# A change to a kernel

A Trainium2 kernel in Tile. Each change is traced through the code before it is run; then its result is given, and at the end why.

## The inputs

From the reference program:

~~~python
D_MODEL = 1024
BATCH = 1
SEQ = 1024
DEPTH = 2
N_MIXERS = 2
N_A_LAYERS = (DEPTH + 1) // 2
N_B_LAYERS = DEPTH // 2
CHUNK = 128
GATE_WIDTH = D_MODEL
GATE_GROUPS = 8
GATE_GROUP_DIM = GATE_WIDTH // GATE_GROUPS
WINDOW_DILATIONS = ((128, 1), (512, 4), (2048, 16))
N_DIL_GROUPS = len(WINDOW_DILATIONS)
ATT_HEADS = 8
HEAD_DIM = 64
ATT_WIDTH = ATT_HEADS * HEAD_DIM
N_BUCKETS = 32
MAX_EXACT = N_BUCKETS // 2
REL_MAX_DISTANCE = max(w for w, _ in WINDOW_DILATIONS)
D_FF = 4 * D_MODEL
EPS = 1e-6
NEG_INF = -1e30
kernel_name = "interleaved_gmlp_dilated_attention_trunk"
_drawn_inputs = setup_inputs
def setup_inputs(seed: int = 0) -> dict:
    key = jax.random.key(seed)
    ks = jax.random.split(key, 16)
    f32 = jnp.float32
    nrm = lambda k, shape, s: jax.random.normal(k, shape, f32) * s
    qkv_cols = 3 * N_DIL_GROUPS * ATT_HEADS * HEAD_DIM
    return {
        "x": jax.random.normal(ks[0], (BATCH, SEQ, D_MODEL), f32),
        "mix_norm_g": 1.0 + nrm(ks[1], (DEPTH, D_MODEL), 0.05),
        "mlp_norm_g": 1.0 + nrm(ks[2], (DEPTH, D_MODEL), 0.05),
        "final_norm_g": 1.0 + nrm(ks[3], (D_MODEL,), 0.05),
        "a_w_in": nrm(ks[4], (N_A_LAYERS, D_MODEL, 2 * GATE_WIDTH), D_MODEL ** -0.5),
        "a_ln_g": 1.0 + nrm(ks[5], (N_A_LAYERS, GATE_WIDTH), 0.05),
        "a_ln_b": nrm(ks[6], (N_A_LAYERS, GATE_WIDTH), 0.02),
        "a_w_s": nrm(ks[7], (N_A_LAYERS, GATE_GROUPS, CHUNK, CHUNK), CHUNK ** -0.5),
        "a_b_s": 1.0 + nrm(ks[8], (N_A_LAYERS, GATE_GROUPS, CHUNK), 0.1),
        "a_w_out": nrm(ks[9], (N_A_LAYERS, GATE_WIDTH, D_MODEL), GATE_WIDTH ** -0.5),
        "b_w_qkv": nrm(ks[10], (N_B_LAYERS, D_MODEL, qkv_cols), D_MODEL ** -0.5),
        "b_w_out": nrm(ks[11], (N_B_LAYERS, ATT_WIDTH, D_MODEL), ATT_WIDTH ** -0.5),
        "rel_bias": nrm(ks[12], (N_BUCKETS, N_DIL_GROUPS * ATT_HEADS), 0.5),
        "w_up": nrm(ks[13], (DEPTH, D_MODEL, D_FF), D_MODEL ** -0.5),
        "w_down": nrm(ks[14], (DEPTH, D_FF, D_MODEL), D_FF ** -0.5),
    }
def setup_inputs(seed=0):
    import zlib
    import numpy as np
    out = dict(_drawn_inputs(seed))
    spreads = {}
    factors = {'a_ln_g': 2.7, 'a_ln_b': 6.621}
    for name, (base, spread) in spreads.items():
        noise = np.random.default_rng([zlib.crc32(name.encode()), seed]).standard_normal(out[name].shape)
        drawn = base * np.exp(spread * noise) if base else spread * noise
        out[name] = __import__('jax').numpy.asarray(drawn.astype(out[name].dtype))
    for name, factor in factors.items():
        out[name] = (out[name] * factor).astype(out[name].dtype)
    return out
~~~

## The kernel

This version passes the check below. Parts that the changes do not touch are left out, as marked.

~~~python
from contextlib import ExitStack, nullcontext
import numpy as np
import concourse.bass as bass
import concourse.tile as tile
from concourse import mybir
from concourse._compat import with_exitstack
from concourse.masks import make_identity
F32 = mybir.dt.float32
F32R = mybir.dt.float32r
AF = mybir.ActivationFunctionType
ALU = mybir.AluOpType
PSUM = bass.MemoryType.PSUM
DRAM = bass.MemoryType.DRAM
P = 128
D = 1024
S = 1024
HALF = 512
KT = D // P
# ... lines 19 to 23 left out
def half(s):
    return slice(s * HALF, (s + 1) * HALF)
def blk(b, n=1):
    return slice(b * P, (b + n) * P)
class Event:
    def __init__(self):
        self.t = None
class Flow:
    def __init__(self):
        self.t, self.side = 0.0, []
    def add(self, gen, after=0.0):
        self.side.append([gen, (None, self.t + after)])
# ... lines 36 to 48 left out
    def pump(self):
        while True:
            for s in self.side:
                at = self.ready(s)
                if at is not None and at <= self.t:
                    self.step(s)
                    break
            else:
                return
# ... lines 58 to 60 left out
    def until(self, there):
        while not there():
            at = [a for a in (self.ready(s) for s in self.side) if a is not None]
            self.t = max(self.t, min(at))
            self.pump()
    def drain(self):
        while self.side:
            at = [a for a in (self.ready(s) for s in self.side) if a is not None]
            self.t = max(self.t, min(at))
            self.pump()
ORDER = (1, 2, 0)
COL = 0.422
TRANSPOSE = 115.0
PRIO = 60
WARM = 11
MMB = 3
LAT = dict(sum=2600.0, rms=2600.0, tile=1600.0, gate=8500.0, soft=4200.0, turn=3800.0, fe=1300.0, v=2000.0, qk=2700.0, merge=2600.0, out=700.0, fex=3.0, ve=1600.0, vd=6000.0)
@with_exitstack
def trunk(ctx: ExitStack, tc: tile.TileContext, xT, w_u, w_v, w_o, w_s, b_s, w_qkv, w_vt, w_bo, rel,
          w_up, w_dn, w_dl, vecs, onehot, outT):
# ... lines 81 to 90 stand in the diff
    ctx.enter_context(tc.manual_schedule(engines={mybir.EngineType.PE}))
    def temp():
        return tpool.tile([P, HALF], F32, tag="t", name="t")
    def spare():
        return tpool.tile([P, HALF], F32, tag="b", name="b", bufs=2)
    def rtemp():
        return tpool.tile([P, HALF], F32R, tag="t", name="tr")
    def slot(shape=(P, S), dtype=F32, name="s"):
# ... lines 99 to 105 stand in the diff
            return self
        def both(self):
            return self.hi, self.lo
    def pair(name="y"):
        return Pair(slot((P, 2, HALF), F32R, name))
    def wpair(name="wp"):
        return Pair(wpool.tile([P, 2, HALF], F32R, tag="w", name=name))
    def raw():
        return tpool.tile([P, HALF], F32, tag="r", name="r", bufs=4)
    def load(src, t=None):
        src, n = src if isinstance(src, list) else [src], 0
        t = raw() if t is None else t
        for x in src:
            nc.sync.dma_start(t[:, n:n + x.shape[1]], x)
            n += x.shape[1]
        return t[:, 0:n]
    def mm_bank():
        return psm.tile([P, HALF], F32, tag="mm", name="mm")
    def at_bank():
        return psa.tile([P, HALF], F32, tag="at", name="at")
    def matmul(out, lhsT, rhs, passes=1, **kw):
        nc.tensor.matmul(out, lhsT, rhs, **kw)
        n = 1
        for d in rhs.shape[1:]:
            n *= d
        flow.pe(max(n, 64) * COL * passes)
    def transpose(out, src):
        nc.tensor.transpose(out, src, ident)
        flow.pe(TRANSPOSE)
    vec = const.tile([P, 7, KT], F32, name="vec")
    nc.scalar.dma_start(vec, vecs)
    ident = const.tile([P, P], F32, name="ident")
    make_identity(nc, ident)
    ones = const.tile([P, P], F32, name="ones")
    nc.vector.memset(ones, 1.0)
    scalars = small.tile([P, 2], F32, name="scalars", bufs=1)
# ... lines 142 to 159 stand in the diff
        n = len(cols)
        for k in range(n) if ks is None else ks:
            c = cols[k]
            flow.until(lambda: len(x) > k)
            matmul(bank, hi[:, c], x[k][0], start=(k == 0), stop=False)
            matmul(bank, hi[:, c], x[k][1], start=False, stop=False)
            matmul(bank, lo[:, c], x[k][0], start=False, stop=(k == n - 1))
            flow.pump()
    KCOLS = [blk(k) for k in range(KT)]
    roots = []
    def rsqrt(src, scale, out=None):
        n = src.shape[1]
        sd = small.tile([P, n], F32, tag="sd", name="sd")
        roots.append(nc.scalar.activation(sd, src, AF.Sqrt, bias=eps, scale=scale).ins)
        v = small.tile([P, n], F32, tag="rv", name="rv")
        nc.vector.tensor_scalar(v, src, scale, EPS, op0=ALU.mult, op1=ALU.add)
        r = small.tile([P, n], F32, tag="rr", name="rr")
        nc.vector.reciprocal(r, sd)
        a = small.tile([P, n], F32, tag="ra", name="ra")
# ... lines 179 to 183 left out
    class Square:
# ... lines 185 to 187 left out
        def add(self, k):
            sq = temp()[:, 0:self.n]
            nc.scalar.activation(sq, h[k][:, self.cols], AF.Square)
            if k == 0:
                self.acc = sq
                self.parts = [sq]
            elif k < KT - 1:
                nc.gpsimd.tensor_tensor(self.acc, self.acc, sq, op=ALU.add)
            elif self.n < HALF:
                self.parts.append(sq)
            else:
                nc.vector.tensor_tensor(self.acc, self.acc, sq, op=ALU.add)
        def rms(self, out=None):
            ps = at_bank()
# ... lines 202 to 213 left out
    def normed(sq, gi, out):
# ... lines 215 to 217 left out
        for k in range(KT):
            t = temp()
            nc.vector.scalar_tensor_tensor(t, h[k][:, sq.cols], vec[:, gi, k:k + 1], pb, op0=ALU.mult, op1=ALU.mult)
            hi, lo = pair().both()
# ... lines 222 to 224 left out
    def start_norm(sq, gi):
        out = []
        flow.add(normed(sq, gi, out), LAT["sum"])
        return out
    def add_h(o, cols, ps):
        x = h[o][:, cols]
        nc.vector.tensor_tensor(x, x, ps, op=ALU.add)
    def both(w, cols, ys, out):
        for s in range(2):
            b = mm_bank()
            mm(b, w, cols, ys[s])
            out(s, b)
    SEVEN = (1, 5, 7, 6, 2, 3, 4)
    def three(bank, w, c, x, start, stop, own=slice(0, HALF), **kw):
        matmul(bank, w.hi[:, c], x.hi[:, own], start=start, stop=False, **kw)
        matmul(bank, w.hi[:, c], x.lo[:, own], start=False, stop=False, **kw)
        matmul(bank, w.lo[:, c], x.hi[:, own], start=False, stop=stop, **kw)
    def product(bank, w, xs, more=False):
        for k, x in enumerate(xs):
            three(bank, w, blk(k), x, not more and k == 0, k == len(xs) - 1, skip_group_check=True)
            flow.pump()
    class Weights:
        def __init__(self, src, own=None, place=None):
# ... lines 248 to 252 left out
        def split(self, p, src):
            self.w[p] = self.place().split(src)
        def steps(self):
            r, tt = self.r, nc.gpsimd.tensor_tensor
# ... lines 257 to 259 left out
            tt(r[1, 0], r[1, 0], r[1, 1], op=ALU.add)
            tt(r[1, 1], r[1, 0], r[0, 0], op=ALU.subtract)
            yield
            self.split(1, r[0, 0])
            tt(r[0, 0], r[0, 1], r[1, 1], op=ALU.subtract)
            yield
            for p, src in ((5, r[1, 0]), (7, r3), (6, r[1, 1]), (2, r[0, 1]), (3, r[0, 0])):
                self.split(p, src)
                yield
    def ahead(w):
        it = w.steps() if w else iter(())
        return lambda: next(it, None)
    def plain(layer, q):
        w = {}
        for j in range(2):
            for i in range(2):
                w[i, j] = wpair().split(load(w_up[layer, q, i, j]))
        return w
    class Terms:
        def __init__(self):
            self.blocks = {(j, s): [] for j in range(2) for s in range(2)}
            self.t = {1: self.blocks[0, 0], 2: self.blocks[1, 0], 3: self.blocks[1, 1], 4: [], 5: [], 6: [], 7: []}
            self.kept = []
        def first(self, sq, gi):
            r = sq.rms()
            yield LAT["rms"]
            pb = spread(r)
            for k in range(KT):
                if k < 4:
                    self.kept.append(slot((P, 2, HALF), F32, "keep"))
                y = self.kept[k % 4][:, k // 4, :]
                nc.vector.scalar_tensor_tensor(y, h[k][:, sq.cols], vec[:, gi, k:k + 1], pb, op0=ALU.mult, op1=ALU.mult)
                x = pair().split(y)
                yield LAT["tile"]
                self.blocks[k // 4, 0].append(x)
        def second(self, sq, gi):
            r = sq.rms()
            yield LAT["rms"]
            pb = spread(r)
            tt = nc.vector.tensor_tensor
            for k in range(4):
                y, x, (y0, y1) = [], [], (self.kept[k][:, j, :] for j in range(2))
                for j in range(2):
                    o = 4 * j + k
                    t = raw()
                    nc.vector.scalar_tensor_tensor(t, h[o][:, sq.cols], vec[:, gi, o:o + 1], pb, op0=ALU.mult, op1=ALU.mult)
                    y.append(t)
                    x.append(pair().split(t))
                t1, t2 = spare(), spare()
                tt(t1, y[0], y0, op=ALU.subtract)
                tt(t2, y[1], t1, op=ALU.subtract)
                nc.gpsimd.tensor_tensor(y0, y[1], y[0], op=ALU.subtract)
                nc.gpsimd.tensor_tensor(y1, y1, t2, op=ALU.subtract)
                yield 2 * LAT["tile"]
                for j in range(2):
# ... lines 315 to 324 stand in the diff
            nc.gpsimd.tensor_copy(t4, self.kept[3][:, 1, :])
            return lambda: self.t[4].append(pair("t4").split(t4))
    def start_terms(sq, s, gi, terms):
        flow.add((terms.second if s else terms.first)(sq, gi), LAT["sum"])
    vg = {}
    wsh = slot((P, 8, P), F32R, "wsh")
    wsl = slot((P, 8, P), F32R, "wsl")
    rb = slot((P, 8, P), F32, "rb")
    rsb = slot(name="rsb")
    rs = const.tile([P, 8], F32, name="rs")
    ys = [[], []]
    sq = [Square(half(0)), Square(half(1))]
    def load_x(s, k):
        nc.sync.dma_start(h[k][:, half(s)], xT[k * P:(k + 1) * P, half(s)])
    def scaled(s, k):
        x, g = h[k][:, half(s)], vec[:, 0, k:k + 1]
        hi, lo = pair().both()
# ... lines 342 to 345 left out
        nc.vector.scalar_tensor_tensor(lo, x, g, hi.bitcast(F32), op0=ALU.mult, op1=ALU.subtract)
# ... lines 347 to 359 left out
    def gate_weights():
# ... lines 361 to 367 left out
        for i in range(2):
            ps = at_bank()
# ... lines 370 to 378 left out
    def spatial():
        for n in range(8):
# ... lines 381 to 389 left out
            for i in range(2):
                t, hi, lo = temp(), rtemp(), rtemp()
# ... lines 392 to 396 left out
            for i in range(2):
                hi, lo = parts[i]
                ps = at_bank()
# ... lines 400 to 420 left out
    for gi, chunks in enumerate(((0, 1, 2), (3, 4, 5), (6, 7))):
        banks = {}
# ... lines 423 to 470 left out
    def u_split(s):
        out = []
        for m in range(8):
            hi, lo = pair().both()
# ... lines 475 to 489 left out
    sq = [Square(half(0)), Square(half(1))]
    terms = Terms()
    for tiles in ((0, 1), (2,), (3,), (4, 5, 6, 7)):
        w = [weight(w_o[m]) for m in tiles]
        for s in range(2):
# ... lines 495 to 499 left out
            if tiles[-1] == 7:
                start_terms(sq[s], s, 1, terms)
                if s == 0:
                    first = [plain(0, q) for q in range(2)]
    hidden = {}
    def hidden_tile(k, what):
        if (k, what) not in hidden:
            hidden[k, what] = dram.tile([P, HALF], F32, tag=f"hid{k}_{what}", name=f"hid{k}_{what}", bufs=1)
        return hidden[k, what]
    def kept(k, terms):
        for what, t in terms.items():
            nc.sync.dma_start(hidden_tile(k, what), t)
    def squared(t, src=None):
        nc.scalar.activation(t, t if src is None else src, AF.Relu)
        nc.scalar.activation(t, t, AF.Square)
    def hidden_terms(q, c11, c21, c12, c22, t2, store=True):
        t3 = spare()
        nc.vector.tensor_tensor(t3, c22, c12, op=ALU.subtract)
        nc.vector.tensor_tensor(c12, c12, c11, op=ALU.subtract)
        if store:
            kept(q, {1: c11, 3: c22, 7: t3, 5: c12})
        nc.vector.tensor_tensor(t2, c22, c12, op=ALU.subtract)
        t4 = spare()
        nc.vector.tensor_tensor(t4, c21, t2, op=ALU.subtract)
# ... lines 524 to 530 stand in the diff
        c = {}
        def held_terms(q):
            hidden_terms(q, c[q, 0, 0], c[q, 1, 0], c[q, 0, 1], c[q, 1, 1], c[q, 0, 0])
        for s in range(2):
            banks = [at_bank() if (n < 2) == (s == 1) else mm_bank() for n in range(4)]
            if s == 0:
                banks = [mm_bank() if n < 3 else at_bank() for n in range(4)]
            order = [(j, k) for j in range(2) for k in range(4)] if s == 0 else [(j, k) for k in range(4) for j in range(2)]
            for n, (j, k) in enumerate(order):
                xs = x.blocks[j, s]
                flow.until(lambda: len(xs) > k)
                for b, (q, i) in zip(banks, tiles):
                    three(b, first[q][i, j], blk(k), xs[k], n == 0, n == 7)
                    flow.pump()
            for b, (q, i) in zip(banks, tiles):
                c[q, i, s] = temp()
                with tc.high_priority(offset=PRIO):
# ... lines 548 to 555 left out
        for q in range(2, 16):
            down = Down(layer) if q == 15 else None
            wn = down.weights(0) if down else up_weights(q + 1)
            more = ahead(wn)
# ... lines 560 to 605 left out
            product(a, w[2], x.t[2], True)
            more()
            c11 = temp()
            squared(c11, a)
            product(d, w[3], x.t[3], True)
            more()
            c12 = temp()
            nc.vector.tensor_tensor(c12, u, d, op=ALU.add)
            squared(c12)
            product(e, w[4], x.t[4], True)
            more()
            c21 = temp()
# ... lines 618 to 620 left out
                hidden_terms(q, c11, c21, c12, c22, u)
            elif q == 14:
                held = hidden_terms(q, c11, c21, c12, c22, u, False)
            else:
# ... lines 625 to 631 stand in the diff
            self.order = [14, *range(14)]
            self.x = {k: {} for k in self.order}
            self.u = {}
            self.todo = [(t % 4, range(max(0, t - 3), min(t, 14) + 1)) for t in range(18)]
        def weights(self, t, **kw):
            a, ks = self.todo[t]
            runs = []
            for k in (self.order[i] for i in ks):
                if runs and k == runs[-1][1]:
                    runs[-1][1] += 1
                else:
                    runs.append([k, k + 1])
            return Weights(lambda i, j: [w_dn[self.layer, a, i, j][:, lo * P:hi * P] for lo, hi in runs], **kw)
        def take(self, k, src, which):
            for p in which:
                self.x[k][p] = pair("hx").split(src[p])
        def early(self, which):
            src = {}
            for n, p in enumerate(which):
# ... lines 651 to 658 left out
        def run(self, w):
            for t, (a, ks) in enumerate(self.todo):
                hs = {(i, s): h[a + 4 * i][:, half(s)] for i in range(2) for s in range(2)}
                wn = None
                if t < 17:
                    wn = self.weights(t + 1, **(dict(own=temp, place=pair) if t == 16 else {}))
                more = ahead(wn)
# ... lines 666 to 668 left out
                def add(i, s, src, engine=nc.vector):
                    return engine.tensor_tensor(hs[i, s], hs[i, s], src, op=ALU.add).ins
# ... lines 671 to 695 left out
                b = at_bank()
                product(b, w[6], xs(6))
                then(nc.vector.tensor_tensor(self.u[a], self.u[a], b, op=ALU.add).ins, 6)
                product(a_, w[2], xs(2), True)
                then(add(0, 0, a_), 2)
                product(d, w[3], xs(3), True)
# ... lines 702 to 705 left out
                product(e, w[4], xs(4), True)
# ... lines 707 to 709 left out
                w = wn
        def ends(self, s):
            if s == 0:
                self.xe = {}
# ... lines 714 to 720 stand in the diff
                sq = Square(cols)
                for o in range(8):
                    b = mm_bank()
                    for j in range(2):
# ... lines 725 to 730 stand in the diff
    nc.vector.memset(tab[32:33, :], NEG)
    nc.scalar.dma_start(tab[0:32, :], rel)
    bvec = dram.tile([8, 3, VEC], F32, name="bvec", bufs=1)
    def bias_rows():
        for g in range(3):
            oh = temp()
            nc.scalar.dma_start(oh[0:33, 0:VEC], onehot[:, g, :])
            yield 12000
            ps = at_bank()
            matmul(ps[0:8, 0:VEC], tab[:, 8 * g:8 * g + 8], oh[0:33, 0:VEC], passes=4, start=True, stop=True)
            bv = temp()
            nc.vector.tensor_copy(bv[0:8, 0:VEC], ps[0:8, 0:VEC])
            nc.sync.dma_start(bvec[:, g, :], bv[0:8, 0:VEC])
# ... lines 744 to 756 stand in the diff
        w = 2 * P if g < 2 else P
        if g < 2:
            nc.sync.dma_start(rev.rearrange("p (a b) -> p a b", a=2),
                              bass.AP(tensor=bvec.tensor, offset=off, ap=[[1, P], [3 * VEC, 2], [1, 2 * P]]))
        else:
            nc.vector.memset(rev[:, 0:2 * P], NEG)
            for r in range(2):
                nc.sync.dma_start(
                    rev[64 * r:64 * r + 64, 0:2 * P].rearrange("p (a b) -> p a b", a=2)[:, :, 64 - 64 * r:128 - 64 * r],
                    bass.AP(tensor=bvec.tensor, offset=off + 64, ap=[[1, 64], [3 * VEC, 2], [1, 64]]))
        t = spare().rearrange("p (a b) -> p a b", a=2)
        src = rev[:, 0:2 * w]
        nc.vector.tensor_copy(t[:, :, 0:w], bass.AP(tensor=src.tensor, offset=src.offset + w - 1,
                                                    ap=[list(src.ap[0]), [w, 2], [-1, w]]))
        return t
    def permuted(t, s, g):
        d = DIL[g]
        if g == 0:
            return t[:, half(s)]
        n = HALF // d
        return t.rearrange("p (r q) -> p q r", r=d)[:, s * n:(s + 1) * n, :]
    def own(t, g):
        return t if g == 0 else t.rearrange("p (q r) -> p q r", r=DIL[g])
    units = [(hp, g) for hp in range(4) for g in ORDER]
    NU = len(units)
    class Unit:
        pass
    U = []
# ... lines 785 to 824 stand in the diff
            yield U[i - 1].pv, 0
        u.V = [slot((P, 4, 4, 64), F32R, "V") for _ in range(2)]
        src = vd[i // 4][:, i % 4]
        for e in range(2):
            t = u.V[e].bitcast(F32).rearrange("p b a c -> p b (a c)")
            if u.g == 0:
                nc.sync.dma_start(t, src.rearrange("(e b p) a c -> e p b (a c)", e=2, p=P)[e])
            elif u.g == 1:
                nc.sync.dma_start(t, src.rearrange("(e p b) a c -> e p b (a c)", e=2, p=P)[e])
            else:
                x = src.rearrange("(q e b r) a c -> e r q b (a c)", q=64, e=2, b=4)
# ... lines 836 to 909 stand in the diff
        elif g == 1:
            keys = [(2 * j, 1), (2 * j, 2)]
        else:
            keys = [(2 * j - 1, 2) if j else (0, 1), (2 * j, 2)]
        at = [0, keys[0][1] * P]
        return keys, at, at[1] + keys[1][1] * P
    def scores(u, j):
        keys, at, width = geometry(u.g, j)
        sb = [at_bank(), at_bank()]
        for i in range(2):
            kc = blk(*keys[i])
            c = slice(at[i], at[i] + keys[i][1] * P)
            for a, b in ((0, 0), (0, 1), (1, 0)):
                for hd in range(2):
                    r = slice(64 * hd, 64 * hd + 64)
                    matmul(sb[hd][:, c], u.q[a][r, blk(2 * j + i)], u.k[b][r, kc],
                           start=(a == 0 and b == 0), stop=(a == 1))
        ps = []
        for hd in range(2):
# ... lines 929 to 939 left out
    def turned(u, j, ps, last=False):
        _, _, width = geometry(u.g, j)
        out = []
        for p in ps:
            pt = at_bank()
# ... lines 945 to 951 left out
    def values(u, j, pts):
        keys, at, _ = geometry(u.g, j)
        parts = {}
        for i in range(2):
            for x in range(keys[i][1]):
                parts.setdefault(keys[i][0] + x, []).append((at[i] + x * P, i * P))
        pv = at_bank()
        for hd in range(2):
            lst = list(parts.items())
            for n, (kb, cs) in enumerate(lst):
                pc, oc, w = cs[0][0], hd * 2 * P + cs[0][1], len(cs) * P
                tv, at_ = place(u.g, kb)
                va = u.V[tv][:, at_, 2 * hd:2 * hd + 2, :]
                for e in range(2):
                    matmul(pv[:, oc:oc + w], va, pts[hd][e][:, pc:pc + w], start=(hd == 0 and n == 0 and e == 0),
                           stop=(n == len(lst) - 1 and e == 1), skip_group_check=True)
        for hd in range(2):
            r, x = slice(64 * hd, 64 * hd + 64), slice(64 - 64 * hd, 128 - 64 * hd)
# ... lines 970 to 976 stand in the diff
        def begin(n):
            i, j = seq[n]
            u = U[i]
            if j == 0:
                u.st = small.tile([P, 8, 2, 2], F32, tag=f"st{u.g}", name=f"st{u.g}", bufs=2)
            done[n] = scores(u, j)
            if u.g == 0 and j % 2:
                flow.add(merge(u.hp, j // 2), LAT["soft"])
            if j == 3:
                u.scored.t = flow.t
# ... lines 987 to 989 left out
        yield U[0].qk, LAT["qk"]
        ts = begin(0)
        for n, (i, j) in enumerate(seq[:-4]):
            u = U[i]
            yield max(0.0, ts + LAT["soft"] - flow.t)
            ts = None
            pts = turned(u, j, done.pop(n))
            if n + 1 < len(seq):
                nu = U[seq[n + 1][0]]
                if nu.qk.t is not None and nu.qk.t + LAT["qk"] <= flow.t:
                    ts = begin(n + 1)
            yield LAT["turn"]
            yield u.v, 0
            if j == 0:
                if u.hp > 0:
                    yield merged[u.hp - 1, 1], 0
                u.N = slot(name="N")
            values(u, j, pts)
            if j == 3:
                u.pv.t = flow.t
            if u.g == 0 and j % 2:
                valued[u.hp, j // 2].t = flow.t
            if ts is None:
                yield nu.qk, LAT["qk"]
# ... lines 1014 to 1020 stand in the diff
                values(u, j, pts[j])
            valued[u.hp, x].t = flow.t
        yield 600
# ... lines 1024 to 1030 stand in the diff
            if j % 2:
                flow.add(pair(j // 2), LAT["turn"] - 1000)
    ex = {}
    def exchange(u):
        g = u.g
        sc = dram.tile([S, 4], F32, tag=f"sc{g}", name=f"sc{g}")
        if g == 1:
            dst = sc.rearrange("(n q r) v -> q r n v", n=2, r=4)
            nc.sync.dma_start(dst, u.st.rearrange("p (r n) a b -> p r n (a b)", n=2))
        else:
            dst = sc.rearrange("(q b r) v -> r q b v", b=8, r=2)
            for r in range(2):
                nc.sync.dma_start(dst[r], u.st[64 * r:64 * r + 64].rearrange("p b a c -> p b (a c)"))
        e = small.tile([P, 8, 2, 2], F32, tag=f"ex{g}", name=f"ex{g}", bufs=1)
# ... lines 1045 to 1047 left out
    def merge(hp, i):
        us_ = {u.g: u for u in U if u.hp == hp}
# ... lines 1050 to 1082 left out
        rest = None
        fe_ns = LAT["fe"] * (2.2 if hp == 3 else LAT["fex"])
        for g in (1, 2):
            fe = factors(g)
            yield fe_ns
            pb = spread_factors(fe)
            t = temp()
            nc.vector.tensor_tensor(own(t, g), permuted(us_[g].N, i, g), own(pb, g), op=ALU.mult)
            if rest is None:
                rest = t
            else:
                nc.vector.tensor_tensor(rest, rest, t, op=ALU.add)
        fe = factors(0)
        yield fe_ns
        yield valued[hp, i], 0
        N = us_[0].N[:, half(i)]
        pb = spread_factors(fe)
        with tc.high_priority(offset=PRIO):
# ... lines 1101 to 1167 stand in the diff
    def final(sq):
        r = sq.rms()
        yield LAT["rms"]
        pb = spread(r)
        n = HALF // sq.n
        out = outT.rearrange("(k p) t -> p k t", p=P)
        for k in range(0, KT, n):
            t = temp().rearrange("p (k t) -> p k t", k=n)
            for i in range(n):
                nc.vector.scalar_tensor_tensor(t[:, i, :], h[k + i][:, sq.cols], vec[:, 4, k + i:k + i + 1],
                                               pb[:, 0:sq.n], op0=ALU.mult, op1=ALU.mult)
            nc.sync.dma_start(out[:, k:k + n, sq.cols], t)
            yield LAT["out"]
    def finish(sq):
        flow.add(final(sq), LAT["sum"])
    mlp(1, terms, first, [(half(0), finish), (quarter(2), finish), (quarter(3), finish)])
# ... lines 1184 to 1201 left out
def kernel(**inputs):
# ... lines 1203 to 1208 left out
    vt = a["b_w_qkv"][0].reshape(D, 3, 3, 4, P)[:, 2].transpose(0, 2, 1, 3)[:, :, ORDER, :].reshape(KT, P, 3, HALF).transpose(2, 0, 1, 3)
    up = a["w_up"].reshape(2, 2, 4, P, 2, 16, P).transpose(0, 5, 4, 1, 3, 2, 6).reshape(2, 16, 2, 2, P, HALF)
    dn = a["w_down"].reshape(2, 2, 16, P, 2, 4, P).transpose(0, 5, 4, 1, 3, 2, 6)
    arrays = {
        "xT": a["x"][0].T,
        "w_u": _stationary(w_in[:, :D]),
        "w_v": w_in[:, D:].reshape(KT, P, D),
# ... lines 1216 to 1218 left out
        "w_qkv": _stationary(qkv),
        "w_vt": vt,
        "w_bo": a["b_w_out"][0].reshape(4, P, D),
        "rel": a["rel_bias"],
        "w_up": up,
        "w_dn": dn[..., 0:15, :].reshape(2, 4, 2, 2, P, 15 * P),
        "w_dl": dn[..., 15, :].transpose(0, 1, 4, 2, 3, 5).reshape(2, 4, P, HALF),
        "vecs": np.stack([col(a["mix_norm_g"][0]), col(a["mlp_norm_g"][0]), col(a["mix_norm_g"][1]),
                          col(a["mlp_norm_g"][1]), col(a["final_norm_g"]), col(a["a_ln_g"][0]),
# ... lines 1228 to 1234 stand in the diff
        maps[f"in_{name}"] = v
        args.append(nc.dram_tensor(f"in_{name}", v.shape, mybir.dt.from_np(v.dtype), kind="ExternalInput").ap())
    args.append(nc.dram_tensor("outT", (D, S), F32, kind="ExternalOutput").ap())
    with tile.TileContext(nc) as tc:
        trunk(tc, *args)
    r = run_bass_kernel_spmd(nc, [maps], core_ids=[0])
    return np.ascontiguousarray(r.results[0]["outT"].T).reshape(1, S, D)
~~~

## The check

Each version is built for the chip and then run in the instruction-level simulator with its race detector on. The run must end, and the outputs must be finite and agree with the reference within bounds. A version can fail by a data race, a semaphore race, a deadlock, NaN or inf, wrong values, a read of memory that it has not written, or a refusal by the build. The simulator fills memory that was never written with NaN and refuses most reads of bytes that still belong to an earlier tile. Tile gives a tile its slot at its first write; tiles of one tag take their slots in the order in which the code first writes them, while other ready work may be reordered; a deadlock over slots is found when the kernel is built.

## Change 1, to the kernel above

~~~diff
--- before.py
+++ after.py
@@ -81,10 +81,10 @@
     nc = tc.nc
     flow = Flow()
     const = ctx.enter_context(tc.tile_pool(name="const", bufs=1))
-    slots = ctx.enter_context(tc.tile_pool(name="slots", bufs=28))
+    slots = ctx.enter_context(tc.tile_pool(name="slots", bufs=38))
     wpool = ctx.enter_context(tc.tile_pool(name="wpool", bufs=8))
-    tpool = ctx.enter_context(tc.tile_pool(name="tpool", bufs=8))
-    small = ctx.enter_context(tc.tile_pool(name="small", bufs=4))
+    tpool = ctx.enter_context(tc.tile_pool(name="tpool", bufs=11))
+    small = ctx.enter_context(tc.tile_pool(name="small", bufs=3))
     psm = ctx.enter_context(tc.tile_pool(name="psm", bufs=MMB, space=PSUM))
     psa = ctx.enter_context(tc.tile_pool(name="psa", bufs=8 - MMB, space=PSUM))
     dram = ctx.enter_context(tc.tile_pool(name="dram", bufs=2, space=DRAM))
@@ -99,7 +99,7 @@
         return slots.tile(list(shape), dtype, tag="s", name=name)
     class Pair:
         def __init__(self, t):
-            self.hi, self.lo = t[:, 0, :], t[:, 1, :]
+            self.hi, self.lo = t if isinstance(t, tuple) else (t[:, 0, :], t[:, 1, :])
         def split(self, src):
             n = src.shape[1]
             split(self.hi[:, 0:n], self.lo[:, 0:n], src)
@@ -142,18 +142,18 @@
     eps, warm = scalars[:, 0:1], scalars[:, 1:2]
     nc.vector.memset(eps, EPS)
     nc.scalar.activation(warm, eps, AF.Copy)
-    h = [const.tile([P, S], F32, name=f"h{k}") for k in range(KT)]
+    h = [slot(name="h") for k in range(KT)]
     idle = psa.tile([P, HALF], F32, tag="at", name="idle")
     for _ in range(WARM):
         nc.tensor.matmul(idle[:, 0:P], ones, ones, start=True, stop=True)
     def split(hi, lo, src):
         nc.scalar.activation(hi, src, AF.Copy)
         nc.vector.tensor_tensor(lo, src, hi.bitcast(F32), op=ALU.subtract)
-    def weight(src):
+    def weight(src, own=None):
         lo = wpool.tile([P, D], F32R, tag="w", name="wlo")
         hi = wpool.tile([P, D], F32R, tag="w", name="whi")
         for i in range(2):
-            split(hi[:, half(i)], lo[:, half(i)], load(src[:, half(i)]))
+            split(hi[:, half(i)], lo[:, half(i)], load(src[:, half(i)], own and own()))
         return hi, lo
     def mm(bank, w, cols, x, ks=None):
         hi, lo = w
@@ -315,10 +315,10 @@
                     self.blocks[j, 1].append(x[j])
                 self.t[5].append(pair("t1").split(t1))
                 self.t[6].append(pair("t2").split(t2))
-        def rest(self):
+        def rest(self, n=3):
             for k, x in enumerate(self.kept):
                 self.t[7].append(pair("t3").split(x[:, 0, :]))
-                if k < 3:
+                if k < n:
                     self.t[4].append(pair("t4").split(x[:, 1, :]))
         def last(self):
             t4 = temp()
@@ -524,7 +524,7 @@
         if store:
             kept(q, {2: c21, 6: t2, 4: t4})
         return {1: c11, 3: c22, 7: t3, 5: c12, 2: c21, 6: t2, 4: t4}
-    def mlp(layer, x, first, last):
+    def mlp(layer, x, first, last, stored=None):
         def up_weights(q):
             return Weights(lambda i, j: w_up[layer, q, i, j])
         tiles = [(q, i) for q in range(2) for i in range(2)]
@@ -625,7 +625,7 @@
                 kept(q, {(0, 0): c11, (1, 0): c21, (0, 1): c12, (1, 1): c22})
             w = wn
         down.run(w)
-        down.close(last)
+        down.close(last, stored)
     class Down:
         def __init__(self, layer):
             self.layer = layer
@@ -714,7 +714,7 @@
                 self.we = [pair("we").split(load(w_dl[self.layer, a], temp())) for a in range(4)]
             for j in range(2):
                 self.xe[j, s] = pair("xe").split(load(hidden_tile(15, (j, s)), temp()))
-        def close(self, last):
+        def close(self, last, stored=None):
             for cols, after in last:
                 s, n = cols.start // HALF, cols.stop - cols.start
                 own = slice(cols.start - s * HALF, cols.stop - s * HALF)
@@ -725,6 +725,8 @@
                         three(b[:, 0:n], self.we[o % 4], blk(2 * (o // 4) + j), self.xe[j, s], j == 0, j == 1, own)
                         flow.pump()
                     add_h(o, cols, b[:, 0:n])
+                    if stored:
+                        nc.sync.dma_start(stored[o][s], h[o][:, cols])
                     sq.add(o)
                 after(sq)
     tab = small.tile([33, 24], F32, name="tab", bufs=1)
@@ -744,13 +746,15 @@
     def value_weights(r, place=None):
         return [(place or wpair)().split(load(w_vt[r, k])) for k in range(KT)]
     flow.add(bias_rows())
-    nxt, firsts = [], []
+    firsts = []
+    terms_a = Terms()
+    hd = [[dram.tile([P, HALF], F32, name=f"hd{m}_{s}", bufs=1) for s in range(2)] for m in range(KT)]
     def begin_attention(sq):
-        if not nxt:
+        s = sq.cols.start // HALF
+        if s == 0:
             firsts.extend(value_weights(0))
-        nxt.append(start_norm(sq, 2))
-    mlp(0, terms, first, [(half(s), begin_attention) for s in range(2)])
-    ys = nxt
+        start_terms(sq, s, 2, terms_a)
+    mlp(0, terms, first, [(half(s), begin_attention) for s in range(2)], hd)
     def bias_tile(hp, g):
         off = bvec.offset + (2 * hp * 3 + g) * VEC
         rev = temp()
@@ -785,40 +789,65 @@
     for hp, g in units:
         u = Unit()
         u.hp, u.g = hp, g
-        u.qk, u.scored, u.v_first, u.v, u.pv = Event(), Event(), Event(), Event(), Event()
+        u.qk, u.scored, u.v, u.pv = Event(), Event(), Event(), Event()
         U.append(u)
     merged = {(hp, i): Event() for hp in range(4) for i in range(2)}
     valued = {(hp, i): Event() for hp in range(4) for i in range(2)}
-    projected = {(hp, i): Event() for hp in range(4) for i in range(2)}
     vd = [dram.tile([S, 4, 4, 64], F32, name=f"vd{r}", bufs=1) for r in range(3)]
+    unit_w = [{} for _ in range(NU)]
+    AHEAD = 7
+    def unit_weights():
+        tt = nc.gpsimd.tensor_tensor
+        for i, w in enumerate(unit_w):
+            n = 3 * (U[i].hp * 3 + U[i].g)
+            r00, r10, r01, r11 = (load(w_qkv[n + a][:, half(b)]) for a, b in ((0, 0), (1, 0), (0, 1), (1, 1)))
+            w[1] = wpair().split(r00)
+            tt(r10, r10, r11, op=ALU.add)
+            tt(r00, r10, r00, op=ALU.subtract)
+            yield
+            w[6] = wpair().split(r00)
+            yield
+            w[2] = wpair().split(r01)
+            tt(r01, r01, r00, op=ALU.subtract)
+            yield
+            w[5] = wpair().split(r10)
+            tt(r10, r11, r00, op=ALU.subtract)
+            yield
+            for p, src in ((7, r10), (3, r01), (4, r11)):
+                w[p] = wpair().split(src)
+                yield
+    coming = unit_weights()
+    def more():
+        next(coming, None)
     def all_values():
+        ws, wn = firsts, []
         for r in range(3):
-            ws, wn = (firsts if r == 0 else wn), None
-            n = min(4, NU - 1 - 4 * r)
-            groups = [range(4), range(4, 8)] if r == 0 else [(b,) for b in range(8)]
-            if r == 2:
-                groups = groups[:5] + [(5, 6, 7)]
-            for bs in groups:
-                if r < 2 and bs[0] == (4 if r == 0 else 2):
-                    wn = value_weights(r + 1, pair if r == 0 else None)
-                banks = [at_bank() if len(bs) > 1 and (x == 3 or bs[0]) else mm_bank() for x in range(len(bs))]
-                for k in range(KT):
-                    w = ws[k]
-                    for b, bank in zip(bs, banks):
-                        y = ys[b // 4]
-                        flow.until(lambda: len(y) > k)
-                        c, o = blk(b % 4), bank[:, 0:n * P]
-                        matmul(o, y[k][0][:, c], w.hi[:, 0:n * P], start=(k == 0), stop=False)
-                        matmul(o, y[k][0][:, c], w.lo[:, 0:n * P], start=False, stop=False)
-                        matmul(o, y[k][1][:, c], w.hi[:, 0:n * P], start=False, stop=(k == KT - 1))
+            for s in range(2):
+                ks = range(KT) if s == 0 else [4 * j + k for k in range(4) for j in range(2)]
+                banks = [mm_bank() if s == 0 and x < 3 else at_bank() for x in range(4)]
+                for n, k in enumerate(ks):
+                    y = terms_a.blocks[k // 4, s]
+                    flow.until(lambda: len(y) > k % 4)
+                    for b, bank in enumerate(banks):
+                        x, w, c = y[k % 4], ws[k], blk(b)
+                        matmul(bank, x.hi[:, c], w.hi, start=(k == 0), stop=False)
+                        matmul(bank, x.hi[:, c], w.lo, start=False, stop=False)
+                        matmul(bank, x.lo[:, c], w.hi, start=False, stop=(k == KT - 1))
                         flow.pump()
-                for b, bank in zip(bs, banks):
+                    if s and r < 2:
+                        wn.append((k, wpair().split(load(w_vt[r + 1, k]))))
+                    elif s and n < AHEAD:
+                        more()
+                for b, bank in enumerate(banks):
                     v = slot((P, 4, 4, 64), F32R, "vs")
-                    p4 = bank[:, 0:n * P].rearrange("p (u a c) -> p u a c", u=n, a=2)
-                    hi, lo = v[:, 0:n, 0:4:3, :], v[:, 0:n, 1:3, :]
+                    p4 = bank.rearrange("p (u a c) -> p u a c", u=4, a=2)
+                    hi, lo = v[:, :, 0:4:3, :], v[:, :, 1:3, :]
                     nc.scalar.activation(hi, p4, AF.Copy)
                     nc.vector.tensor_tensor(lo, p4, hi.bitcast(F32), op=ALU.subtract)
-                    nc.sync.dma_start(vd[r][blk(b), 0:n], v[:, 0:n].bitcast(F32))
+                    nc.sync.dma_start(vd[r][blk(4 * s + b)], v.bitcast(F32))
+            if r == 0:
+                terms_a.rest(4)
+            ws, wn = dict(wn), []
     def v_load(i):
         u = U[i]
         if i > 0:
@@ -836,74 +865,62 @@
                 for r in range(2):
                     nc.sync.dma_start(t[64 * r:64 * r + 64], x[e, r])
         yield LAT["vd"]
-        u.v_first.t = u.v.t = flow.t
+        u.v.t = flow.t
     def place(g, kb):
         return (kb % 2, kb // 2) if g == 1 else (kb // 4, kb % 4)
-    def v_side(i, src, part):
+    def unit_qk(i):
         u = U[i]
-        if i > 0:
-            yield U[i - 1].pv, 0
-        if u.V is None:
-            u.V = [slot((P, 4, 4, 64), F32R, "V") for _ in range(2)]
-        pt = at_bank()
-        for b in range(4):
-            transpose(pt[:, blk(b)], src[:, blk(b)])
-        p4 = pt.rearrange("p (b a c) -> p b a c", b=4, a=2)
-        hi, lo = u.V[part][:, :, 0:4:3, :], u.V[part][:, :, 1:3, :]
-        with tc.high_priority(offset=PRIO):
-            nc.scalar.activation(hi, p4, AF.Copy)
-            nc.vector.tensor_tensor(lo, p4, hi.bitcast(F32), op=ALU.subtract)
-        u.left -= 1
-        first = u.left == 1
-        yield LAT["v"]
-        (u.v_first if first else u.v).t = flow.t
-    def unit_qkv(i):
-        u = U[i]
-        g = u.g
-        u.V, u.left = None, 2
+        g, w = u.g, unit_w[i]
         u.bias = bias_tile(u.hp, g)
-        load = lambda m: weight(w_qkv[3 * (u.hp * 3 + g) + m])
-        qk, vt = {}, {}
-        def out(m, s, ps):
-            src = own(ps, g)
-            if i == NU - 1 and m == 2 and s == 0:
-                half_done.t = flow.t
-            if m == 2:
-                if g < 2:
-                    t = temp()
-                    dst = t if g == 0 else t.rearrange("p (r q) -> p q r", r=4)
-                    with tc.high_priority(offset=PRIO):
-                        nc.scalar.activation(dst, src, AF.Copy)
-                    flow.add(v_side(i, t, s), LAT["ve"])
-                else:
-                    for e in range(2):
-                        if s == 0:
-                            vt[e] = temp()
-                        nc.scalar.activation(vt[e].rearrange("p (r q) -> p q r", r=8)[:, 32 * s:32 * s + 32, :],
-                                             src[:, :, 8 * e:8 * e + 8], AF.Copy)
-                        if s == 1:
-                            flow.add(v_side(i, vt[e], e), LAT["ve"])
-                return
-            if s == 0:
-                if m == 1 and i > 0:
-                    flow.until(lambda: U[i - 1].scored.t is not None)
+        flow.add(v_load(i))
+        x = terms_a.t
+        qk = {}
+        def place_of(m, s):
+            if m not in qk:
                 qk[m] = [slot((P, S), F32R, f"{'qk'[m]}{e}") for e in range(2)]
-            hi, lo = qk[m]
-            hi, lo = permuted(hi, s, g), permuted(lo, s, g)
+            return [permuted(t, s, g) for t in qk[m]]
+        def halves(m, s, src):
+            hi, lo = place_of(m, s)
             sc = -0.125 if m == 0 else 1.0
             with tc.high_priority(offset=PRIO):
                 nc.scalar.activation(hi, src, AF.Copy, scale=sc)
                 nc.vector.scalar_tensor_tensor(lo, src, sc, hi.bitcast(F32), op0=ALU.mult, op1=ALU.subtract)
-            if m == 1 and s == 1:
-                u.q, u.k = qk[0], qk[1]
-                u.qk.t = flow.t
-        if i < NU - 1:
-            flow.add(v_load(i))
-        for m in range(3 if i == NU - 1 else 2):
-            w = load(m)
-            if i == NU - 1 and m:
-                proj_load(m + 1)
-            both(w, KCOLS, ys, lambda s, b: out(m, s, b))
+        def total(x0, x1, t=None):
+            t = temp() if t is None else t
+            with tc.high_priority(offset=PRIO):
+                nc.vector.tensor_tensor(t, x0, x1, op=ALU.add)
+            return t
+        a = mm_bank()
+        product(a, w[1], x[1])
+        more()
+        c = temp()
+        with tc.high_priority(offset=PRIO):
+            nc.scalar.activation(c, a, AF.Copy)
+        b = mm_bank()
+        product(b, w[6], x[6])
+        more()
+        total(c, b, c)
+        product(a, w[2], x[2], True)
+        more()
+        halves(0, 0, own(a, g))
+        d = mm_bank()
+        product(d, w[5], x[5])
+        more()
+        k1 = total(c, d)
+        e = mm_bank()
+        product(e, w[7], x[7])
+        more()
+        if i > 0:
+            flow.until(lambda: U[i - 1].scored.t is not None)
+        halves(1, 1, own(total(k1, e, k1), g))
+        product(d, w[3], x[3], True)
+        more()
+        halves(0, 1, own(total(c, d), g))
+        product(e, w[4], x[4], True)
+        more()
+        halves(1, 0, own(total(c, e), g))
+        u.q, u.k = qk[0], qk[1]
+        u.qk.t = flow.t
     def geometry(g, j):
         if g == 2:
             keys = [(2 * j, 1), (2 * j + 1, 1)]
@@ -970,7 +987,6 @@
             o, c = u.N[r, 2 * j * P:(2 * j + 2) * P], slice(hd * 2 * P, (hd + 1) * 2 * P)
             nc.scalar.activation(o, pv[x, c], AF.Copy)
             nc.vector.tensor_tensor(o, o, pv[r, c], op=ALU.add)
-    half_done = Event()
     def attention():
         seq = [(i, j) for i in range(NU) for j in range(4)]
         done = {}
@@ -1014,7 +1030,7 @@
                 ts = begin(n + 1)
         u, n0, pts, at = U[-1], len(seq) - 4, {}, {0: ts}
         def pair(x):
-            yield (u.v if x else u.v_first), 0
+            yield u.v, 0
             if x == 0:
                 u.N = slot(name="N")
             for j in (2 * x, 2 * x + 1):
@@ -1024,7 +1040,6 @@
         at[1] = begin(n0 + 1)
         for j in range(4):
             yield max(0.0, at[j] + LAT["soft"] - flow.t)
-            yield half_done, 0
             pts[j] = turned(u, j, done.pop(n0 + j), True)
             if j < 2:
                 at[j + 2] = begin(n0 + j + 2)
@@ -1101,67 +1116,64 @@
             nc.vector.tensor_tensor(N, N, pb, op=ALU.mult)
             nc.vector.tensor_tensor(N, N, rest, op=ALU.add)
         yield LAT["sum"]
-        if hp in (1, 2) or (hp, i) == (0, 1):
-            yield projected[min(hp + i - 1, 1), 1 if hp == 2 else 1 - i], 0
         split_N(hp, i)
-        if hp < 2:
-            flow.add(project_side(hp, i), 1600)
         merged[hp, i].t = flow.t
-    outs = {}
+    outs, kept_outs = {}, {}
     def split_N(hp, i):
-        hi, lo = pair("o").both()
+        t = slot((P, 2, HALF), F32R, "o")
         N = [u for u in U if u.hp == hp and u.g == 0][0].N
-        split(hi, lo, N[:, half(i)])
-        outs[hp, i] = (hi, lo)
+        split(t[:, 0, :], t[:, 1, :], N[:, half(i)])
+        if hp < 3:
+            od = dram.tile([P, 2, HALF], F32, name=f"od{hp}_{i}", bufs=1)
+            nc.sync.dma_start(od, t.bitcast(F32))
+            kept_outs[hp, i] = od
+        else:
+            outs[hp, i] = Pair(t)
+    def outs_load(hp, i):
+        t = slot((P, 2, HALF), F32R, "o")
+        nc.sync.dma_start(t.bitcast(F32), kept_outs[hp, i])
+        outs[hp, i] = Pair(t)
     wbo = {}
     def proj_load(hp):
         if hp not in wbo:
-            wbo[hp] = weight(w_bo[hp])
-    def proj_mm(hp, i, m, b, start, stop):
-        proj_load(hp)
-        w, x = wbo[hp], outs[hp, i]
-        matmul(b, w[0][:, blk(m)], x[0], start=start, stop=False)
-        matmul(b, w[0][:, blk(m)], x[1], start=False, stop=False)
-        matmul(b, w[1][:, blk(m)], x[0], start=False, stop=stop)
-    LEFT = 4
-    def project(hp, i, m):
-        b = mm_bank()
-        proj_mm(hp, i, m, b, True, True)
-        add_h(m, half(i), b)
-    def project_side(hp, i):
-        for m in range(8 - LEFT * ((hp, i) == (1, 1))):
-            project(hp, i, m)
-            yield 900
-        projected[hp, i].t = flow.t
+            wbo[hp] = weight(w_bo[hp], temp)
     all_values()
     flow.add(attention())
     for i in range(NU):
-        unit_qkv(i)
+        unit_qk(i)
+    def h_load(s):
+        for m in range(KT):
+            nc.sync.dma_start(h[m][:, half(s)], hd[m][s])
+    h[:] = [slot(name="h") for k in range(KT)]
+    for hp in range(2):
+        proj_load(hp)
+        outs_load(hp, 0)
+    h_load(0)
+    proj_load(2)
+    flow.until(lambda: (2, 0) in kept_outs)
+    outs_load(2, 0)
+    for hp in range(2):
+        outs_load(hp, 1)
+    h_load(1)
     sq = [Square(half(0)), Square(half(1))]
     terms = Terms()
-    for m in range(8 - LEFT, 8):
-        project(1, 1, m)
-        flow.pump()
+    def project(i, hps, after):
+        for m in range(KT):
+            b = mm_bank()
+            for hp in hps:
+                three(b, Pair(wbo[hp]), blk(m), outs[hp, i], hp == hps[0], hp == hps[-1])
+                flow.pump()
+            add_h(m, half(i), b)
+            after(m)
+    project(0, range(3), lambda m: None)
+    flow.until(lambda: (2, 1) in kept_outs)
+    outs_load(2, 1)
+    proj_load(3)
+    project(1, range(3), lambda m: None)
+    first = [plain(1, 0)]
     for i in range(2):
-        flow.until(lambda: (2, i) in outs)
-        banks = [mm_bank() for _ in range(MMB)]
-        for m in range(MMB):
-            proj_mm(2, i, m, banks[m], True, False)
-            flow.pump()
-        if i == 0:
-            first = [plain(1, 0)]
-        proj_load(3)
         flow.until(lambda: (3, i) in outs)
-        for m in range(8):
-            if m < MMB:
-                b = banks[m]
-            else:
-                b = mm_bank()
-                proj_mm(2, i, m, b, True, False)
-            proj_mm(3, i, m, b, False, True)
-            add_h(m, half(i), b)
-            sq[i].add(m)
-            flow.pump()
+        project(i, [3], sq[i].add)
         start_terms(sq[i], i, 3, terms)
     first.append(plain(1, 1))
     quarter = lambda i: slice(i * 256, (i + 1) * 256)
@@ -1228,7 +1240,7 @@
                           col(a["a_ln_b"][0])], axis=1),
         "onehot": _onehot(),
     }
-    nc = bacc.Bacc("TRN2", target_bir_lowering=False, num_devices=1)
+    nc = bacc.Bacc("TRN2", target_bir_lowering=False, num_devices=1, dynamic_dma_scratch_size=128)
     maps, args = {}, []
     for name, v in arrays.items():
         v = np.ascontiguousarray(v)
~~~

### Trace

1. Diff, in order.
 - Pools: slots 28→38, "t" 8→11, small 4→3. `Pair` accepts a tuple.
 - `h` moves from const to tag "s". `weight` gains `own`.
 - `rest(n=3)` gains a count. `mlp`/`close` gain `stored`, which writes h halves to DRAM `hd`.
 - Attention inputs become `Terms` (`terms_a`) instead of `start_norm`.
 - `unit_weights` forms seven weight pairs per unit. `all_values` makes all 12 V units, and `v_load` now serves the last unit too.
 - `v_side`, `unit_qkv`, `v_first`, `half_done`, `projected` go. `unit_qk` uses seven products.
 - Merged outputs go to DRAM `od`, h is reloaded into new slots, and projection runs at the end. DMA scratch becomes 128 bytes.

2. Space, in bytes per partition. slots 38×4096 = 155648, wpool 32768, tpool (11+2+4)×2048 = 34816: together 223232. Const without h: vec 224, ident 512, ones 512, rs 32 = 1280. Small tiles counted here: st 3×2×128 = 768, ex 256, tab 96, scalars padded to about 32: 1152. Sum 225664 of 229376−128 less a little, about 229,100, leaving about 3,400 for the other small tags. The old version held 208896+1280+1152 = 211328 under about 212,800, so those tags took at most about 1,500 at four buffers and take about 1,150 at three. It fits if the scratch size is honoured.

3. h in slots. During `mlp`, 38−8 = 30 slots remain against 28 before, so the widest Down window (4 ks × 7 = 28 pairs) still fits. `stored[o][s]` copies h after `add_h` for each half, both halves being covered. Old h is last read in `terms_a.second`; `h[:] = [...]` runs after `all_values`, which waits on `blocks[1, 1]`. Could a pending generator then index new h too early? `second` appends that block after its h reads, so no.

4. Peak while `terms_a` is built: h 8, kept 4, first-half pairs 8, second-half pairs 8, t1/t2 pairs 8 = 36. we/xe (8) are released by the close matmuls, and h falls two tiles per k of `second`. The "vs" tiles leave by their own DMA. `rest(4)` adds 8, then kept frees: 32 live in r=1,2, leaving 6 for vs.

5. Values. s=0 order is 0..7; s=1 order is 0,4,1,5,2,6,3,7, so `start=(k == 0)` is first and `stop=(k == KT - 1)` last. Banks: 3 mm + 1 at, then 4 at of 5. A `spread` bank may occupy the fifth; it is released by `second`, whose inputs need only earlier PE work. Weights: each `wn` pair is requested after ws[k]'s last matmul, so wpool's 8 rotate. In r=2 seven `more()` calls match the seven yields, filling unit 0 exactly. Its four raws are the whole "r" tag, and no other user of it is printed until `plain(1, 0)`.

6. Algebra. With A rows q,k: r10 = A21+A22 (S1); r00 = S1−A11 (S2); r01 = A12−S2 (S4); r10 = A22−S2 = A11−A21 (S3). Pairs 1,6,2,5,7,3,4 = A11,S2,A12,S1,S3,S4,A22. Terms: t5 = x01−x00, t6 = x11−t5, t7 = x11−x01, t4 = x10−t6 (the sign already flipped). Outputs: a = P1+P2 → q,0. c+P5+P7 → k,1. c+P5+P3 → q,1. c+P7+P4 → k,0. Each matches its `halves(m, s, ...)`. `c` is copied from bank a before P2 accumulates, and the tile dependency orders that read before the next write.

7. Continued accumulation: `product(a, w[2], x[2], True)` never restarts. The Trainium skill's PSUM page says that a matmul without first_mm adds where the bit is set, and that another first_mm there clears the bits over the whole bank. Three mm banks: a, b, d, then e takes b's after `total(c, b, c)`. No cycle.

8. Attention slots: t1..t7 hold 28, leaving 10. Unit i: q,k 4, V 2; N up to 3; next q 2: 11. Is that a slot deadlock? Take the worst order, at the first unit of a new hp: N3, q,k(i+1) 4, V(i+1) 2, q-hi(i+2) = 10; q-lo(i+2) waits, and o(hp,1) and N(i+1) queue behind it. The N of g=0 needs o; if the other two N's stay held too, the exit is scores(i+1, 3).

9. Running that exit: PE order is scores 0, turned 0, scores 1, values 0, turned 1, scores 2, values 1, turned 2, scores 3. pv0 and pv1 stay stuck since N(i+1) has no slot: 2 of 5 at banks. turned and scores each take 2, and 3 remain. On the projection side a is held by the pending q, d stays live, e reuses b: three banks suffice until `flow.until(... scored ...)`. After scores 3, q,k(i+1) frees 4: q-lo, o, N follow. It closes, narrowly; temps held are c, k1, four P halves, two scores and a few for merge, against 11. Softmax's own temps are in unprinted lines.

10. V order: `v_load(i)` waits `U[i - 1].pv`, so V never exceeds two generations. Removing `v_first` leaves the last `pair` waiting `u.v`, now set by `v_load`. Removing `half_done` drops only an emission delay; data dependencies remain with Tile.

11. Ending. `h[:]` takes 8 of the slots freed by the terms. `outs_load(0..1, 0/1)` runs after unit 11's wait on scored(10); hp 1 was merged before unit 6's values, so `kept_outs` has the keys. hp 2 is guarded by `flow.until`. wbo uses 4×2 = 8 wpool tiles; `plain(1, 0)` comes after `project(1, range(3), ...)`, when six are free. `Pair(wbo[hp])` gets (hi, lo) in order. The loads through `own` use temps, so raws are left alone. h halves 0 and 1 are loaded before their `add_h`; `hd` and `od` are named single tiles, each written before its read.

12. Operands: gpsimd touches only SBUF; PSUM is read by ACT and DVE with at most one PSUM input (`total(c, d)`). Legal.

13. Weighing. No printed line gives a fault. The riskiest new access is the q/N/o slot chain with 10 free slots, closed by scores 3 needing only the 3 remaining at banks; next is the tight SBUF sum. The forecast is a pass, with a build deadlock as the main alternative.

Verdict before the run: it passes the check (chance of passing: 77 in 100).

### Result

The version read memory that it had not written, or went out of bounds.

~~~text
RuntimeError: Attempt to read data for sbuf tensor keep_14685 (id: 2069) accessed memory that's potentially conflicting with
  - t4_8837 (line 99, id: 1295)
~~~

## Trying a fix

The message says a read of `keep_14685` met bytes still belonging to `t4_8837`, so part of the keep tile was unwritten. In the last `Terms`, `first` writes `kept[0][:, 1, :]` only at k=4, at 2600 + 2600 + 4×1600 = 11600 flow ns after its start. The change's `project(i, [3], sq[i].add)` leaves 8×3×512×0.422, about 5186, before `second` is added; after 5200 more, at about 10386, it reads that half, unless the wait for `outs[3, 1]` was long. The old loop spent about 10370 projecting two heads' groups. `t4_8837` is likely from `terms_a.rest(4)`. The repair must order `second`'s reads after `first`'s writes; a guard in `Terms` covers all three uses, where a longer latency would only guess.

~~~diff
--- before.py
+++ after.py
@@ -281,4 +281,5 @@
             self.t = {1: self.blocks[0, 0], 2: self.blocks[1, 0], 3: self.blocks[1, 1], 4: [], 5: [], 6: [], 7: []}
             self.kept = []
+            self.whole = [Event() for _ in range(4)]
         def first(self, sq, gi):
             r = sq.rms()
@@ -290,4 +291,6 @@
                 y = self.kept[k % 4][:, k // 4, :]
                 nc.vector.scalar_tensor_tensor(y, h[k][:, sq.cols], vec[:, gi, k:k + 1], pb, op0=ALU.mult, op1=ALU.mult)
+                if k >= 4:
+                    self.whole[k - 4].t = flow.t
                 x = pair().split(y)
                 yield LAT["tile"]
@@ -299,4 +302,6 @@
             tt = nc.vector.tensor_tensor
             for k in range(4):
+                if self.whole[k].t is None:
+                    yield self.whole[k], 0
                 y, x, (y0, y1) = [], [], (self.kept[k][:, j, :] for j in range(2))
                 for j in range(2):
~~~

Each `second` step now emits its reads only after `first` has emitted the write of the second half, so Tile sees a write to depend on. Where the event is already set, nothing is yielded and the order stays. No tile is added; `second` holds its spread bank slightly longer, within five at banks. The wait uses the `yield event, 0` form printed elsewhere. A slot deadlock from the shifted order, or wrong values later in layer 1, remain possible but less likely. Chance of passing: 86 in 100.

The patched version passed the check.

The run bears out the missing order between `first` and `second`; that this happened in the last `Terms` rests on flow-time arithmetic, and the lines of `Flow` that decide when a side generator is ready and step it are left out. The patch cures the fault: each read is emitted after the write of that half, so Tile can order them. It gives up a little early emission of `second` where it would arrive first. Starting `second` later at `start_terms` would mend only that call. The patched version was not run on a chip.

## Why change 1 failed

The rule comes from the check and the order of the code: a tile's slot starts at its first write, and a half not yet written still holds the earlier owner's bytes; in code without run-time loops, such as this, Tile makes a read wait only for a write emitted before it. Only estimated time in `flow` kept the two generators apart, and `second` needs to start at least 6400 after `first`.

A chip would be harmed by the code's own order: `y1` is computed from stale bytes, then `first` overwrites it, so `rest` splits a normalized tile instead of the t4 term.

The trace in hindsight. Step 11 walked through `project(1, range(3), ...)` and the loads but never visited `start_terms(sq[i], i, 3, terms)` after the shortened `project(i, [3], ...)`. Step 3 asked about a pending generator only for `h`, and step 4 counted the kept tiles as slots without asking which half was written when. In the failing version nothing printed makes `second` wait for `first`: its only yields are `LAT` delays. Working through `COL`, `LAT["tile"]` and the matmul counts, 48 before and 24 after, would have shown that the gap can fall below 6400.

Step 11 asked of the DRAM tiles whether each is written before its read, but the same question was not put to `kept`. Step 13's "No printed line gives a fault" was therefore false, and its deadlock alternative did not occur: a deadlock over slots is found when the kernel is built, and this run got as far as a read that the simulator refused.

To carry over. When a change alters the work or the delays between two generators spaced only by estimated time, recompute both timelines for every tile that one writes and the other reads; a tile written in halves needs this check for each half.
